# A change to a kernel

A Trainium2 kernel in Tile for eight cores. Each change is traced through the code before it is run; then its result is given, and at the end why.

## The inputs

From the reference program:

~~~python
D_MODEL = 1024
BATCH = 1
SEQ = 256
DEPTH = 2
HEAD_DIM = 64
N_HEADS_DIFF = 8
N_HEADS_MOBA = 8
DIFF_HALF = HEAD_DIM // 2
MOBA_BLOCK = 256
MOBA_TOPK = 3
MOBA_Q_CHUNK = 64
ATTN_Q_BLOCK = 128
GMLP_CHUNK = 128
GMLP_GROUPS = 8
GMLP_WIDTH = 512
CONV_CH = 512
CONV_KERNEL = 31
D_FF = -(-8 * D_MODEL // (3 * 256)) * 256
ROPE_THETA = 10000.0
EPS = 1e-6
N_EVEN = (DEPTH + 1) // 2
N_ODD = DEPTH // 2
EVEN_IN = 3 * N_HEADS_DIFF * HEAD_DIM + 3 * N_HEADS_MOBA * HEAD_DIM
EVEN_OUT = (N_HEADS_DIFF + N_HEADS_MOBA) * HEAD_DIM
ODD_IN = 2 * GMLP_WIDTH + 2 * CONV_CH
ODD_OUT = GMLP_WIDTH + CONV_CH
kernel_name = "hybrid_diffattn_moba_gmlp_conformer_block"
_first_inputs = setup_float32
_narrow_inputs = setup_float32
~~~

The reference program's inputs, by name, type and shape, before any split over the cores:

~~~text
x: bfloat16 [1, 256, 1024]
attn_norm_g: bfloat16 [2, 1024]
ffn_norm_g: bfloat16 [2, 1024]
ffn_w_in: bfloat16 [2, 1024, 5632]
ffn_w_out: bfloat16 [2, 2816, 1024]
even_w_in: bfloat16 [1, 1024, 3072]
even_w_out: bfloat16 [1, 1024, 1024]
diff_q_norm_g: bfloat16 [1, 32]
diff_k_norm_g: bfloat16 [1, 32]
diff_lambda_q1: bfloat16 [1, 32]
diff_lambda_k1: bfloat16 [1, 32]
diff_lambda_q2: bfloat16 [1, 32]
diff_lambda_k2: bfloat16 [1, 32]
diff_subln_g: bfloat16 [1, 64]
moba_q_norm_g: bfloat16 [1, 64]
moba_k_norm_g: bfloat16 [1, 64]
odd_w_in: bfloat16 [1, 1024, 2048]
odd_b_in: bfloat16 [1, 2048]
odd_w_out: bfloat16 [1, 1024, 1024]
gmlp_ln_g: bfloat16 [1, 512]
gmlp_ln_b: bfloat16 [1, 512]
gmlp_w_s: bfloat16 [1, 8, 128, 128]
gmlp_b_s: bfloat16 [1, 8, 128]
conv_w: bfloat16 [1, 31, 512]
conv_b: bfloat16 [1, 512]
conv_ln_g: bfloat16 [1, 512]
conv_ln_b: bfloat16 [1, 512]
~~~

## The kernel

This version passes the check below. Parts that the changes do not touch are left out, as marked.

~~~python
import math
import numpy as np
import ml_dtypes
import concourse.bass as bass
from concourse import mybir
BF = mybir.dt.bfloat16
F16 = mybir.dt.float16
F32 = mybir.dt.float32
AF = mybir.ActivationFunctionType
ALU = mybir.AluOpType
AX = mybir.AxisListType
G8 = [list(range(8))]
EPS = 1e-6
# ... lines 14 to 16 left out
    A = ("core_a", "core_b", "hbm")
# ... lines 18 to 27 left out
        "conv_ln_g": (None, A),
        "conv_ln_b": (None, A),
    }
def _rope(dim):
    inv = 1.0 / (10000.0 ** (np.arange(0, dim, 2, dtype=np.float32) / np.float32(dim)))
    ang = np.arange(256, dtype=np.float32)[:, None] * inv[None, :].astype(np.float32)
    return np.cos(ang).astype(np.float32), np.sin(ang).astype(np.float32)
# ... lines 35 to 42 stand in the diff
    ET = mybir.EngineType
    with tc.sbuf_pool(name="sb", bufs=1) as sb, tc.psum_pool(name="ps", bufs=1) as ps:
        cnt = [0]
        def T(shape, dt, name):
            cnt[0] += 1
            return sb.tile(shape, dt, name=f"{name}_{cnt[0]}")
        def B(h, bank, dt=F32):
            cnt[0] += 1
            n = 512 if dt == F32 else 1024
            return ps.tile([128, n], dt, name=f"p{bank}{h}_{cnt[0]}", tag=f"{bank}{h}", bufs=1)
        last = {}
        def MM(out, lhsT, rhs, start, stop):
            last["pe"] = PE.matmul(out, lhsT, rhs, start=start, stop=stop)
        def TR(out, in_, ident):
            last["pe"] = PE.transpose(out, in_, ident)
        x_in = ins["x"][0]
        xr = [T([128, 1024], BF, f"xr{h}") for h in range(2)]
# ... lines 60 to 67 stand in the diff
        mneg, mnegT = mneg2[:, 128:256], mnegT2[:, 128:256]
        lamv = T([128, 4, 32], BF, "lamv")
        xres = T([128, 2, 128], BF, "xres")
        wo = [T([128, 8, 128], BF, f"wo{l}") for l in range(2)]
        sg = T([64, 1], BF, "sg")
        gown = T([128, 3], BF, "gown")
        fi = [T([128, 8, 2, 352], BF, f"fi{l}") for l in range(2)]
# ... lines 75 to 81 left out
        idn = np.eye(128, dtype=np.float32)
        c16 = np.zeros((128, 704), np.float32)
        msk = np.where(np.arange(128)[None, :] <= np.arange(128)[:, None], 0.0, NEG)
        c16[:, 128:256] = msk
        c16[:, 384:512] = msk.T
        c16[:, 512:640] = np.triu(np.ones((128, 128)))
        c16[:, 640:704] = np.tile(np.eye(64), (2, 1))
# ... lines 89 to 94 stand in the diff
            if depth and len(thr) >= depth:
                tc.add_manual_dep(i.ins, thr[-depth].ins.name, SYNC, reason="bounded loads in flight")
            if gate is not None:
                tc.add_manual_dep(i.ins, gate.ins.name, SYNC, reason="load placed beside arithmetic")
            thr.append(i)
        def load_start():
            A.dma_start(out=xr[0][:], in_=x_in[0:128, :])
            pid = SP.partition_id()
# ... lines 103 to 123 stand in the diff
        def load_xres(pid):
            load(xres[:], x_in.rearrange("(h p) c -> p h c", p=128)[:, :, bass.ds(pid * 128, 128)])
        def load_sg():
            load(sg[:], ins["diff_subln_g"][0].rearrange("(p o) -> p o", o=1))
        def load_wo(l, nm, **kw):
            for j in range(2):
                load(wo[l][64 * j:64 * j + 64], ins[nm][0, 512 * j:512 * j + 512].rearrange("(r p) c -> p r c", p=64), **kw)
        def load_gown(pid, **kw):
            load(gown[:, 0:2], ins["ffn_norm_g"].rearrange("l p -> p l")[bass.ds(pid * 128, 128), :], **kw)
            load(gown[:, 2:3], ins["attn_norm_g"][1].rearrange("(p o) -> p o", o=1)[bass.ds(pid * 128, 128), :], **kw)
        def load_fi(l, gu, k0, n, pid, **kw):
            src = ins["ffn_w_in"][l].rearrange("(k p) c -> p k c", p=128)
            load(fi[l][:, k0:k0 + n, gu, :], src[:, k0:k0 + n, bass.ds(pid * 352 + 2816 * gu, 352)], **kw)
        def load_fo(l, j, **kw):
            n = (128, 128, 96)[j]
            load(fo[l][0:n, j, :], ins["ffn_w_out"][l, 128 * j:128 * j + n, :], **kw)
        def load_ow(j, pid, **kw):
# ... lines 141 to 146 stand in the diff
            load(bsv[:], ins["gmlp_b_s"][0, 0].rearrange("(p o) -> p o", o=1))
            load(ob[:], ins["odd_b_in"].rearrange("o (g c) -> o g c", g=4)[0:1, :, bass.ds(pid * 64, 64)].partition_broadcast(128))
            for j, nm in enumerate(("gmlp_ln_g", "gmlp_ln_b", "conv_ln_g", "conv_ln_b", "conv_b")):
                load(lnp[:, j, :], ins[nm][0:1, :].partition_broadcast(128))
        epsc = T([128, 1], F32, "eps")
        epsr = T([128, 1], F32, "epsr")
        eps2 = T([128, 2], F32, "eps2")
        nhalf = T([128, 2], F32, "nhalf")
        ones = T([128, 128], BF, "ones")
        wz = T([128, 512], BF, "wz")
# ... lines 157 to 168 stand in the diff
        def setup0():
            for m in (1.0, 4.0):
                V.memset(eps8[m][:], m * EPS / 8)
            V.memset(wz[:], 0.0)
            V.memset(epsc[:], EPS)
            V.memset(epsr[:], EPS ** 0.5)
            V.memset(eps2[:, 0:1], 4 * EPS)
            V.memset(eps2[:, 1:2], EPS)
            V.memset(nhalf[:], -0.5)
# ... lines 178 to 212 stand in the diff
            ls = T([128, 2], F32, "ls")
            PL.tensor_mul(lt[:], lamv[:, 0:4:2, :], lamv[:, 1:4:2, :])
            for j in range(2):
                A.activation(lj[:, j, :], lt[:, j, :], AF.Copy, accum_out=ls[:, j:j + 1])
            le = st[0]["le"] = T([128, 2], F32, "le")
            A.activation(le[:], ls[:], AF.Exp)
        def lam_setup2():
            le = st[0]["le"]
            PL.tensor_sub(nlam[:], le[:, 1:2], le[:, 0:1])
            PL.tensor_scalar_add(nlam[:], nlam[:], -(0.8 - 0.6 * math.exp(0.0)))
        sgc = T([128, 1], F32, "sgc")
        def small_setup():
            PL.memset(sgc[64:128], 1.0)
            PL.tensor_scalar_mul(sgc[0:64], sg[:], 1.0 - (0.8 - 0.6 * math.exp(0.0)))
            PL.tensor_copy(gownf[:], gown[:])
            PL.tensor_copy(cf[:], idb)
        def warm(h, bank, n, cols=512):
            w = B(h, bank)
            for _ in range(n):
                MM(w[:, 0:cols], wz[:, 0:128], wz[:, 0:cols], True, True)
        class Half:
            def __init__(self, rc, n):
                self.rc, self.n = rc, n
            def __getitem__(self, _):
                return self.rc[:, self.n]
        class Cols:
            def __init__(self, al, n):
                self.al, self.n = al, n
            def __getitem__(self, _):
                return self.al[:, :, self.n, :]
        box = {}
        for h in range(2):
            for nm in ("ao", "hxa", "rc0", "hxb", "do", "hxc", "rc1", "al"):
                if nm == "rc1":
                    rc = T([128, 2, 8, 64], BF, f"{nm}{h}")
                    for n in range(2):
                        box[f"{nm}{h}{n}"] = Half(rc, n)
                elif nm == "al":
                    al = T([128, 8, 2, 64], BF, f"{nm}{h}")
                    for n in range(2):
                        box[f"{nm}{h}{n}"] = Cols(al, n)
                else:
                    box[f"{nm}{h}"] = T([128, 8, 128], BF, f"{nm}{h}")
            for nm in ("ssa", "ssb", "ssc"):
                box[f"{nm}{h}"] = T([128, 8, 1], F32, f"{nm}{h}")
# ... lines 258 to 266 left out
        AGP = "R p f -> S p R f"
        st = [{}, {}]
        def transpose_x(h):
            s = st[h]
            s["hT"] = T([128, 8, 128], F16, f"hT{h}")
            s["pa"], s["pb"] = B(h, "a", BF), B(h, "b", BF)
            for k in range(8):
                TR((s["pa"], s["pb"])[k // 4][:, 128 * (k % 4):128 * (k % 4) + 128], xr[h][:, 128 * k:128 * k + 128], idb)
        def evac_x(h, j):
            s = st[h]
            p = (s["pa"], s["pb"])[j][:, 0:512].rearrange("p (k s) -> p k s", k=4)
            V.tensor_mul(s["hT"][:, 4 * j:4 * j + 4, :], p, gaf[:, 4 * j:4 * j + 4].unsqueeze(2).to_broadcast([128, 4, 128]))
        def xstat(h):
            s = st[h]
            junk = T([128, 1024], BF, "junk")
            ss = T([128, 2], F32, "ss")
            A.activation(junk[:], xr[h][:], AF.Square, accum_out=ss[:, 0:1])
# ... lines 284 to 298 stand in the diff
            for k in range(8):
                MM(pv[:, 0:128], s["hT"][:, k, :], wi[:, k, 4:6, :], k == 0, k == 7)
# ... lines 301 to 387 stand in the diff
                MM(s["S"][0][:, 0:512], idb, bm(mneg2, 2), True, False)
                MM(s["S"][1][:, 0:256], idb, mneg2, True, False)
        def scores(h):
# ... lines 391 to 414 stand in the diff
            s["dg"] = T([128, 3, 128], BF, "dg")
            if h == 0:
                V.tensor_reduce(nm[:], s["S"][0][:, 0:384].rearrange("p (m k) -> p m k", m=3), axis=AX.X, op=ALU.max, negate=True)
            else:
                V.tensor_reduce(nm[:, 0:2], s["S"][0][:].rearrange("p (m k) -> p m k", m=2), axis=AX.X, op=ALU.max, negate=True)
        def smax2(h):
            s = st[h]
            nm, dg = s["nm"], s["dg"]
            if h == 0:
                A.activation(dg[:, 2, :], idb, AF.Copy, scale=nm[:, 2:3])
                for m in range(2):
                    V.tensor_scalar_mul(dg[:, m, :], idb, nm[:, m:m + 1])
            else:
                A.activation(dg[:, 1, :], idb, AF.Copy, scale=nm[:, 1:2])
                V.tensor_scalar_mul(dg[:, 0, :], idb, nm[:, 0:1])
                V.tensor_reduce(nm[:, 2:3], s["S"][1][:, 0:256], axis=AX.X, op=ALU.max, negate=True)
                V.tensor_scalar_mul(dg[:, 2, :], idb, nm[:, 2:3])
        def expo(h):
            s = st[h]
            if h == 0:
                s["P"] = T([128, 3, 128], BF, "P0")
                MM(s["E"][0][:, 0:384], ones[:], s["dg"][:].rearrange("p m q -> p (m q)"), False, True)
                A.activation(s["P"][:].rearrange("p m q -> p (m q)"), s["E"][0][:, 0:384], AF.Exp)
            else:
                s["P"] = [T([128, 2, 2, 128], BF, "P1"), T([128, 2, 128], BF, "P2")]
                for b in range(2):
                    MM(s["E"][0][:, 256 * b:256 * b + 256], ones[:], s["dg"][:, 0:2, :].rearrange("p m q -> p (m q)"), False, b == 1)
                for b in range(2):
                    MM(s["E"][1][:, 128 * b:128 * b + 128], ones[:], s["dg"][:, 2, :], False, b == 1)
                A.activation(s["P"][0][:].rearrange("p b m q -> p (b m q)"), s["E"][0][:], AF.Exp)
# ... lines 445 to 451 stand in the diff
                        w = s["P"][:, m, :]
                    else:
                        w = s["P"][0][:, b, m, :] if m < 2 else s["P"][1][:, b, :]
                    MM(po[:, 65 * m:65 * m + 65], w, vt[b][:, m // 2, :], b == 0, b == h)
        def post_a(h):
            s = st[h]
            po = s["po"][:, 0:195].rearrange("p (m d) -> p m d", m=3)
            l1, l2, l3 = (po[:, m, 64:65] for m in range(3))
# ... lines 460 to 467 left out
            s["l"] = (po, l2, l3, ll, rl, zj)
            V.tensor_mul(c[:], l1, nlam[:])
            V.tensor_scalar_mul(ll[:], epsr[:], l1)
            V.tensor_scalar_mul(a1[:], po[:, 0, 0:64], l2)
            V.tensor_scalar(out=ll[:], in0=ll[:], scalar1=l2, scalar2=None, op0=ALU.mult)
            V.scalar_tensor_tensor(out=z[:], in0=po[:, 1, 0:64], scalar=c[:], in1=a1[:], op0=ALU.mult, op1=ALU.add)
        def post_a2(h):
            s = st[h]
            po, l2, l3, ll, rl, zj = s["l"]
            z, es = s["z"], s["es"]
            V.tensor_mul(es[:, 3:4], ll[:], ll[:])
            V.scalar_tensor_tensor(out=zj[:], in0=z[:], scalar=1.0, in1=z[:], op0=ALU.mult, op1=ALU.mult, accum_out=es[:, 0:1])
            V.reciprocal(rl[:], l3)
            A.activation(es[:, 1:2], es[:, 0:1], AF.Ln, scale=1.0 / 64, bias=es[:, 3:4])
            A.activation(es[:, 2:3], es[:, 1:2], AF.Exp, scale=-0.5)
            A.activation(s["o"][:, 64:128], po[:, 2, 0:64], AF.Copy, scale=rl[:])
        def post_b(h):
# ... lines 485 to 487 left out
        def send_o(h, bank):
            s = st[h]
            pt = B(h, bank, BF)
            TR(pt[:, 0:128], s["o"][:], idb)
            s["poT"] = pt
        def send_o2(h, stream):
# ... lines 494 to 496 left out
            if stream == "ao" and h:
                V.tensor_scalar_mul(oT[:], pt[:, 0:128], sgc[:])
            elif stream == "ao":
                A.activation(oT[:], pt[:, 0:128], AF.Copy, scale=sgc[:])
            else:
                V.tensor_copy(oT[:], pt[:, 0:128])
            s["ao"] = gather(f"{stream}{h}", oT[:], AGP)
        def publish_a(h, key, gcol):
# ... lines 505 to 509 left out
        def publish_s(h, key):
# ... lines 511 to 513 left out
            A.activation(s["sqx"][:], px[:, 0:128], AF.Square)
        def publish_x(h, key):
# ... lines 516 to 518 left out
            A.activation(s["xT"][:], px[:, 0:128], AF.Copy)
        def publish_b(h, key):
            s = st[h]
            pss = B(h, "b")
            MM(pss[:, 0:1], s["sqx"][:], ones[:, 0:1], True, True)
            sv = T([128, 1], F32, "sv")
            V.tensor_copy(sv[:], pss[:, 0:1])
            s["ssx"] = gather(f"ss{key}{h}", sv[:], AGP)
        def publish_add(h, key, gcol):
# ... lines 528 to 535 left out
            A.activation(s["sqx"][:], s["xT"][:], AF.Square)
        def rnorm(h, mul):
# ... lines 538 to 540 left out
            V.scalar_tensor_tensor(out=vj[:], in0=s["ssx"][:].rearrange("p r o -> p (r o)"), scalar=mul / 1024,
                                   in1=eps8[mul][:], op0=ALU.mult, op1=ALU.add, accum_out=v[:])
            s["r"] = T([128, 1], F32, "rr")
            PL.tensor_tensor(out=s["r"][:], in0=v[:], in1=nhalf[:, 0:1], op=ALU.pow)
        def out_proj(h, l, res=True):
            s = st[h]
            px = s["px"] = B(h, "a")
            if l == 0:
                MM(px[:, 0:128], xres[:, h, :], idb, True, False)
            elif res:
                MM(px[:, 0:128], cf[:], s["xT"][:], True, False)
            for r in range(8):
                MM(px[:, 0:128], wo[l][:, r, :], s["ao"][:, r, :], not res and r == 0, r == 7)
        FC = ((0, 128), (128, 128), (256, 96))
        def ffn_g(h, l, j):
            s = st[h]
            if j == 0:
                s["pg"] = [B(h, b) for b in ("abc", "cba")[h]]
                s["t1"] = [T([128, n], BF, "t1") for _, n in FC]
            c0, n = FC[j]
            for k in range(8):
                MM(s["pg"][j][:, 0:n], s["hx"][:, k, :], fi[l][:, k, 0, c0:c0 + n], k == 0, k == 7)
        def ffn_r(h):
            s = st[h]
            s["dr"] = T([128, 128], BF, "dr")
            V.tensor_scalar(out=s["dr"][:], in0=idb, scalar1=s["r"][:], scalar2=s["r"][:], op0=ALU.mult, op1=ALU.mult)
        def ffn_gl(h, j):
# ... lines 568 to 570 left out
            A.activation(th[:], s["pg"][j][:, 0:n], AF.Tanh, scale=s["r"][:])
            V.scalar_tensor_tensor(out=s["t1"][j][:], in0=th[:], scalar=1.0, in1=s["pg"][j][:, 0:n], op0=ALU.add, op1=ALU.mult)
        def ffn_t(h, p):
            s = st[h]
            if p == 0:
                s["pt"] = [B(h, "ac"[h]), B(h, "b")]
                for j in range(2):
                    MM(s["pt"][0][:, 128 * j:128 * j + 128], s["t1"][j][:], s["dr"][:], True, True)
            else:
                MM(s["pt"][1][0:96, 0:128], s["t1"][2][:], s["dr"][:], True, True)
        def ffn_t2(h, p):
            s = st[h]
            if p == 0:
                s["tT"] = [T([128, 256], F32, "tT"), T([128, 128], F32, "tTb")]
                A.activation(s["tT"][0][:], s["pt"][0][:, 0:256], AF.Copy)
            else:
                A.activation(s["tT"][1][0:96], s["pt"][1][0:96, 0:128], AF.Copy)
# ... lines 588 to 619 left out
                V.tensor_copy(y, s["py"][0][:])
# ... lines 621 to 665 left out
        def odd_setup_dw():
            cwt = st[0]["cwt"]
            PL.tensor_mul(dw[:], i2.unsqueeze(1).to_broadcast([128, 16, 64]), cwt[:].unsqueeze(2).to_broadcast([128, 16, 64]))
        def odd_setup_b():
            pr = B(1, "d")
            MM(pr[:, 0:1], wmT[:], ones[:, 0:1], True, True)
            rs = T([128, 1], F32, "rsm")
            V.tensor_scalar_mul(rs[:], pr[:, 0:1], 0.5)
            bsf = T([128, 1], F32, "bsf")
            V.tensor_scalar_mul(bsf[:], bsv[:], 0.5)
            V.tensor_scalar(out=Bt[:], in0=lnp[:, 1, :], scalar1=rs[:], scalar2=bsf[:], op0=ALU.mult, op1=ALU.add)
        def odd_setup_c():
            PL.tensor_scalar_mul(g0h[:], lnp[:, 0, :], 0.5)
            PL.tensor_scalar_mul(lnh[:], lnp[:, 2:4, :], 0.5)
            PL.tensor_scalar_mul(cb2[:], lnp[:, 4, :], 2.0)
        def odd_proj(h, k0=0, k1=8):
            s = st[h]
            if k0 == 0:
                s["pp"] = B(h, "a")
            pp = s["pp"]
            for k in range(k0, k1):
                MM(pp[:, 0:256], s["hx"][:, k, :], ow[:, k, :, :], k == 0, k == 7)
        def odd_p(h):
            s = st[h]
            pp, r = s["pp"], s["r"]
            p = s["p"] = [T([128, 128], F32, "podd") for _ in range(2)]
            obf = ob[:].rearrange("p g c -> p (g c)")
            V.scalar_tensor_tensor(out=p[1][:], in0=pp[:, 128:256], scalar=r[:], in1=obf[:, 128:256], op0=ALU.mult, op1=ALU.add)
            t2 = T([128, 64], F32, "t2")
            A.activation(t2[:], p[1][:, 64:128], AF.Tanh, scale=0.5)
            s["t2"] = t2
        def odd_pb(h):
            s = st[h]
            obf = ob[:].rearrange("p g c -> p (g c)")
            V.scalar_tensor_tensor(out=s["p"][0][:], in0=s["pp"][:, 0:128], scalar=s["r"][:], in1=obf[:, 0:128], op0=ALU.mult, op1=ALU.add)
        def odd_p2(h):
# ... lines 702 to 704 left out
            V.scalar_tensor_tensor(out=c2[:], in0=t2[:].unsqueeze(1).to_broadcast([128, 2, 64]), scalar=1.0,
                                   in1=p[1][:, 0:64].unsqueeze(1).to_broadcast([128, 2, 64]), op0=ALU.add, op1=ALU.mult)
        def odd_p3(h):
# ... lines 708 to 710 left out
            A.activation(ga_[:], p[0][:], AF.Square, scale=math.sqrt(0.044715))
            s["ga"] = ga_
        def odd_p4(h):
# ... lines 714 to 716 left out
            V.scalar_tensor_tensor(out=gb_[:], in0=ga_[:], scalar=1.0, in1=p[0][:], op0=ALU.add, op1=ALU.mult)
            s["gb"] = gb_
        def odd_gt(h):
            s = st[h]
            s["gt"] = T([128, 128], F32, "get")
            A.activation(s["gt"][:], s["gb"][:], AF.Tanh, scale=math.sqrt(2.0 / math.pi))
        def odd_ct(h):
            s = st[h]
            pl, pu = B(h, "b", BF), B(h, "c", BF)
            TR(pl[:, 0:128], s["c2"][:].rearrange("p a b -> p (a b)"), idb)
            TR(pu[:, 0:128], s["c2"][:].rearrange("p a b -> p (a b)"), idb)
            t0 = 128 * h
            V.tensor_copy(cbuf[0:64, 30 + t0:158 + t0], pl[0:64, 0:128])
            A.activation(cbuf[64:128, 14 + t0:142 + t0], pu[64:128, 0:128], AF.Copy)
        def odd_gel(h):
# ... lines 732 to 734 left out
            V.scalar_tensor_tensor(out=gl[:], in0=s["gt"][:], scalar=1.0, in1=s["p"][0][:], op0=ALU.add, op1=ALU.mult)
# ... lines 736 to 739 left out
            PL.tensor_mul(s["uG"][:], gl[:, 0:64], g0h[:])
            PL.tensor_mul(s["uB"][:], gl[:, 0:64], Bt[:])
        def odd_conv(h):
            s = st[h]
            t0 = 128 * h
            pc = s["pc"] = B(h, "d")
            for k in range(16):
                MM(pc[:, 0:64], cbuf[:, t0 + k:t0 + k + 128], dw[:, k, :], k == 0, k == 15)
        def odd_cv(h):
# ... lines 749 to 752 left out
            s["rb"] = gather(f"bs{h}", s["bs"][:], "R p g f -> S p g R f")
        def odd_stat(h):
            s = st[h]
            s["mv"] = T([128, 2, 2], F32, "mv")
            for g in range(2):
                V.bn_aggr(out=s["mv"][:, g, :], in_=s["rb"][:, g].rearrange("p a b -> p (a b)"))
            s["rs"] = T([128, 2], F32, "rs")
            ve = T([128, 2], F32, "ve")
            V.tensor_scalar_add(ve[:], s["mv"][:, :, 1], 4 * EPS)
            s["ve"] = ve
            s["yg"] = T([128, 64], F32, "yg")
            V.scalar_tensor_tensor(out=s["yg"][:], in0=s["cv"][:], scalar=s["mv"][:, 1, 0:1], in1=lnh[:, 0, :], op0=ALU.subtract, op1=ALU.mult)
        def odd_sp(h):
            s = st[h]
            PL.tensor_tensor(out=s["rs"][:], in0=s["ve"][:], in1=nhalf[:], op=ALU.pow)
        def odd_fin(h):
            s = st[h]
            z = T([128, 64], BF, "z")
            V.tensor_scalar(out=z[:], in0=s["gl"][:, 64:128], scalar1=s["mv"][:, 0, 0:1], scalar2=s["rs"][:, 0:1], op0=ALU.subtract, op1=ALU.mult)
            s["z1"] = z
        def odd_fin1(h):
# ... lines 774 to 777 left out
            V.scalar_tensor_tensor(out=y[:], in0=s["yg"][:], scalar=s["rs"][:, 1:2], in1=lnh[:, 1, :], op0=ALU.mult, op1=ALU.add)
# ... lines 779 to 781 left out
        def odd_pz(h):
            s = st[h]
            s["pz"] = B(h, "b")
            MM(s["pz"][:, 0:64], wmT[:], s["z1"][:], True, True)
        def odd_fin2(h):
# ... lines 787 to 792 left out
            V.scalar_tensor_tensor(out=o[:, 64:128], in0=yt[:], scalar=1.0, in1=y[:], op0=ALU.add, op1=ALU.mult)
            V.tensor_add(o[:, 0:64], cg[:], s["uB"][:])
        steps = []
        def at(t, fn, *a, **kw):
            steps.append((t, len(steps), lambda: fn(*a, **kw)))
        def both(ts, fn, *a, **kw):
            for h in range(2):
                if ts[h] is not None:
                    at(ts[h], fn, h, *a, **kw)
        env = {}
        def begin():
            env["pid"] = load_start()
            setup0()
        def gains():
# ... lines 807 to 812 stand in the diff
            for gu in range(2):
                for k in range(0, 8, 4):
                    load_fi(0, gu, k, 4, pid)
# ... lines 816 to 827 stand in the diff
                load_wo(1, "odd_w_out", gate=gate)
            elif n == 2:
                for k in range(0, 8, 2):
                    load_fi(1, 0, k, 2, pid, gate=gate)
            elif n == 3:
                for k in range(0, 8, 2):
                    load_fi(1, 1, k, 2, pid, gate=gate)
            else:
                for j in ((0, 2), (1,))[n - 4]:
                    load_fo(1, j, gate=gate)
# ... lines 838 to 936 stand in the diff
                at(u + (0.09, -0.125 if l else -0.195)[h], rnorm, h, 4.0)
                at(u + 0.100, ffn_g, h, l, 0)
                at(u + 0.110, ffn_r, h)
                at(u + 0.125, ffn_gl, h, 0)
                at(u + 0.130, ffn_g, h, l, 1)
                at(u + 0.140, ffn_gl, h, 1)
# ... lines 943 to 961 left out
        at(30.210, out_proj, 1, 0)
        at(30.235, publish_a, 1, "a", 0)
        at(30.262, publish_s, 1, "a")
        at(30.720, publish_x, 1, "a")
        at(30.655, publish_b, 1, "a")
        at(30.656, burst, 1)
        at(30.66, odd_setup_a)
        at(31.136, burst, 2)
# ... lines 970 to 972 left out
        at(31.705, publish_b, 0, "b")
        at(31.707, burst, 3)
# ... lines 975 to 995 left out
        nx(publish_a, 1, "b", 2)
        nx(publish_s, 1, "b")
        nx(odd_stat, 0)
        nx(publish_x, 1, "b")
        nx(odd_sp, 0)
        nx(publish_b, 1, "b")
        nx(burst, 4)
# ... lines 1003 to 1010 left out
        nx(burst, 5)
        nx(odd_p, 1)
        nx(send_o, 0, "c")
        nx(send_o2, 0, "do")
# ... lines 1015 to 1023 left out
        nx(out_proj, 0, 1)
        w(2, 0, "c")
        nx(publish_a, 0, "c", 1)
        nx(publish_s, 0, "c")
        nx(odd_stat, 1)
        nx(publish_x, 0, "c")
        nx(publish_b, 0, "c")
# ... lines 1031 to 1036 left out
        at(50.155, send_o, 1, "c")
        at(50.156, send_o2, 1, "do")
        ffn(50.0, 1)
        at(50.360, out_proj, 1, 1, False)
        at(50.560, publish_add, 1, "c", 1)
        at(50.710, publish_b, 1, "c")
        at(59.0, sum_last, 0)
        at(60.0, sum_last, 1)
        with tc.manual_schedule(engines={ET.PE, ET.Activation, ET.DVE, ET.Pool, ET.SP}):
            with tc.collective(replica_groups=G8, shared_outs=[t[:] for t in box.values()], sems=len(box), stream="all") as cc:
                col["cc"] = cc
                for _, _, fn in sorted(steps, key=lambda s: (s[0], s[1])):
                    fn()
~~~

## The check

Each version is built for the chip and then run in the instruction-level simulator with its race detector on. The run must end, and the outputs must be finite and agree with the reference within bounds. A version can fail by a data race, a semaphore race, a deadlock, NaN or inf, wrong values, a read of memory that it has not written, or a refusal by the build. The simulator fills memory that was never written with NaN and refuses most reads of bytes that still belong to an earlier tile. Tile gives a tile its slot at its first write; tiles of one tag take their slots in the order in which the code first writes them, while other ready work may be reordered; a deadlock over slots is found when the kernel is built. The race detector takes semaphore waits and drains, with what follows from them, as order. Queue order serves between TensorE's matmuls and transposes, except in the row-tile case below; on another engine it does not order a compute instruction's write after an earlier compute instruction's read, whatever the distance. It also counts as data races, when nothing orders them, two engines on one PSUM bank and 32-partition quadrant, reads included; two matmuls from different row tiles of one tiling mode into one bank and quadrant; and two Pool instructions in which different Q7 cores both read or both write the same 16 partitions, the cores being counted from each operand's start partition. A wait on an engine's compute instruction covers its earlier compute instructions. Most reads of SBUF or PSUM bytes last written under another tensor's name are refused, padding included.

## Change 1, to the kernel above

~~~diff
--- before.py
+++ after.py
@@ -35,8 +35,16 @@
 def _tables():
     c32, s32 = _rope(32)
     c64, s64 = _rope(64)
-    t = np.concatenate([c32, -s32, s32, c64, -s64, s64], 1)
-    return np.ascontiguousarray(t.reshape(2, 128, 144).transpose(1, 0, 2).reshape(128, 288).astype(np.float32))
+    t = [np.concatenate([x32, x32, x32, x32, x64, x64], 1).T for x32, x64 in ((c32, c64), (s32, s64))]
+    t = np.stack(t, 1).reshape(128, 2, 2, 128)
+    return np.ascontiguousarray(t.transpose(0, 2, 1, 3).reshape(128, 512).astype(np.float32))
+def _rotate():
+    p = np.zeros((128, 128), np.float32)
+    for o, w in ((0, 16), (32, 16), (64, 32)):
+        for j in range(w):
+            p[o + w + j, o + j] = -1.0
+            p[o + j, o + w + j] = 1.0
+    return p.astype(np.float16)
 def kernel(tc, ins, outs):
     nc = tc.nc
     V, A, PE, PL, SP = nc.vector, nc.scalar, nc.tensor, nc.gpsimd, nc.sync
@@ -60,8 +68,9 @@
         idt = T([128, 128], BF, "idt")
         idb = idt[:]
         wi = T([128, 8, 6, 64], BF, "wi")
-        gn = T([128, 192], BF, "gn")
-        tab = [T([128, 144], F32, f"tab{h}") for h in range(2)]
+        gr = T([2, 128], BF, "gr")
+        tab = [T([128, 2, 128], F32, f"tab{h}") for h in range(2)]
+        rot = T([128, 128], F16, "rot")
         ga8 = T([8, 128], BF, "ga8")
         cst = T([128, 704], BF, "cst")
         mneg2, mnegT2, triu, i2 = cst[:, 0:256], cst[:, 256:512], cst[:, 512:640], cst[:, 640:704]
@@ -89,6 +98,7 @@
         id_d = nc.inline_tensor(idn.astype(ml_dtypes.bfloat16), name="cid")
         cb_d = nc.inline_tensor(c16.astype(ml_dtypes.bfloat16), name="cbf")
         tab_d = nc.inline_tensor(_tables(), name="ctab")
+        rot_d = nc.inline_tensor(_rotate(), name="crot")
         thr = []
         def load(out, in_, depth=0, gate=None):
             i = SP.dma_start(out=out, in_=in_)
@@ -103,21 +113,23 @@
             A.dma_start(out=idt[:], in_=id_d[:])
             A.dma_start(out=ga8[:], in_=ins["attn_norm_g"][0].rearrange("(k p) -> k p", p=128))
             wsrc = ins["even_w_in"][0].rearrange("(k p) (g c) -> p k g c", p=128, g=6)
-            segs = [0, 3, 1, 4, 2, 5]
+            segs = [1, 4, 0, 3, 2, 5]
             ld = lambda j: load(wi[:, :, j, :], wsrc[:, :, segs[j], bass.ds(pid * 64, 64)])
             ld(0)
-            for o, w, nm in ((0, 32, "diff_q_norm_g"), (32, 32, "diff_k_norm_g"), (64, 64, "moba_q_norm_g"), (128, 64, "moba_k_norm_g")):
-                PL.dma_start(out=gn[:, o:o + w], in_=ins[nm][0:1, :].partition_broadcast(128))
+            for i, c in enumerate("kq"):
+                A.dma_start(out=gr[i:i + 1, 0:64].rearrange("o (m d) -> o m d", m=2),
+                            in_=ins[f"diff_{c}_norm_g"][0:1, :].unsqueeze(1).to_broadcast([1, 2, 32]))
+                A.dma_start(out=gr[i:i + 1, 64:128], in_=ins[f"moba_{c}_norm_g"][0:1, :])
             A.preload_act_table_set("natural_log_exp_and_others")
-            ld(1)
+            for j in range(1, 4):
+                ld(j)
+            load(tab[0][:], tab_d[:, 0:256].rearrange("p (i s) -> p i s", i=2))
+            load(rot[:], rot_d[:])
+            load(cst[:, 0:512], cb_d[:, 0:512])
             load(xr[1][:], x_in[128:256, :])
-            load(tab[0][:], tab_d[:, 0:144])
-            ld(2)
-            ld(3)
-            load(tab[1][:], tab_d[:, 144:288])
             ld(4)
             ld(5)
-            load(cst[:], cb_d[:])
+            load(tab[1][:], tab_d[:, 256:512].rearrange("p (i s) -> p i s", i=2))
             for j, nm in enumerate(("diff_lambda_q1", "diff_lambda_k1", "diff_lambda_q2", "diff_lambda_k2")):
                 load(lamv[:, j, :], ins[nm][0:1, :].partition_broadcast(128))
             return pid
@@ -141,6 +153,7 @@
             osrc = ins["odd_w_in"][0].rearrange("(k p) (g c) -> p k g c", p=128, g=4)
             load(ow[:, :, j, :], osrc[:, :, j, bass.ds(pid * 64, 64)], **kw)
         def load_odd_small(pid):
+            load(cst[:, 512:704], cb_d[:, 512:704])
             load(cw[0:16, 0:64], ins["conv_w"][0, 0:16, :])
             load(cw[0:15, 64:128], ins["conv_w"][0, 16:31, :])
             load(ws[:], ins["gmlp_w_s"][0, 0])
@@ -157,12 +170,14 @@
         gaf = T([128, 8], F32, "gaf")
         idh = T([128, 128], F16, "idh")
         cf = T([128, 128], F32, "cf")
-        qz = [T([128, 3, 128], F16, f"qz{h}") for h in range(2)]
+        qz = [[T([128, 128], F16, f"qz{h}") for _ in range(3)] for h in range(2)]
         kT = T([128, 256], F16, "kT")
+        Bo = T([128, 128], BF, "Bo")
+        Lc = T([128, 128], BF, "Lc")
+        scl = T([128, 1], F32, "scl")
+        gkq = T([128, 2], F32, "gkq")
         vt = [T([128, 2, 65], BF, f"v{h}") for h in range(2)]
         cbuf = T([128, 290], BF, "cbuf")
-        gs = T([128, 192], BF, "gs")
-        CS = [[[T([128, 2, 64], F32, f"CS{h}{i}{k}") for k in range(2)] for i in range(2)] for h in range(2)]
         nlam = T([128, 1], F32, "nlam")
         gownf = T([128, 3], F32, "gownf")
         eps8 = {m: T([128, 8], F32, "eps8") for m in (1.0, 4.0)}
@@ -178,35 +193,17 @@
             V.memset(cw[:], 0.0)
             V.memset(cbuf[:], 0.0)
             V.memset(ones[:], 1.0)
+            V.memset(Bo[:], 0.0)
+            for o, w in ((0, 32), (32, 32), (64, 64)):
+                V.memset(Bo[o:o + w, o:o + w], 1.0)
+            V.memset(Lc[:, 0:64], 32.0)
+            V.memset(Lc[:, 64:128], 64.0)
+            V.memset(scl[0:64], 32 ** -0.5)
+            V.memset(scl[64:128], 1.0 / 8)
             for h in range(2):
                 V.memset(vt[h][:, :, 64:65], 1.0)
-                V.memset(qz[h][:], 0.0)
-        def setup_gs(kind):
-            w, o = ((32, 0), (64, 64))[kind]
-            v = lambda t: t[:, o:o + 2 * w].rearrange("p (q f j) -> p q f j", q=2, f=2)
-            for f in range(2):
-                PL.tensor_copy(v(gs)[:, :, f, :], v(gn)[:, :, 1 - f, :])
-        def setup_cs(h, i, kind, eng):
-            t = tab[h]
-            g = (gn, gs)[i]
-            c = CS[h][i][kind]
-            if kind == 0:
-                for q in range(2):
-                    o = c[:, q, :].rearrange("p (m f j) -> p m f j", m=2, f=2)
-                    g0 = g[:, 32 * q:32 * q + 32].rearrange("p (m f j) -> p m f j", m=1, f=2).to_broadcast([128, 2, 2, 16])
-                    if i == 0:
-                        t0 = t[:, 0:16].rearrange("p (m f j) -> p m f j", m=1, f=1).to_broadcast([128, 2, 2, 16])
-                    else:
-                        t0 = t[:, 16:48].rearrange("p (m f j) -> p m f j", m=1, f=2).to_broadcast([128, 2, 2, 16])
-                    eng.tensor_mul(o, g0, t0)
-            else:
-                o = c[:].rearrange("p q (f j) -> p q f j", f=2)
-                g0 = g[:, 64:192].rearrange("p (q f j) -> p q f j", q=2, f=2)
-                if i == 0:
-                    t0 = t[:, 48:80].rearrange("p (q f j) -> p q f j", q=1, f=1).to_broadcast([128, 2, 2, 32])
-                else:
-                    t0 = t[:, 80:144].rearrange("p (q f j) -> p q f j", q=1, f=2).to_broadcast([128, 2, 2, 32])
-                eng.tensor_mul(o, g0, t0)
+                for m in range(3):
+                    PL.memset(qz[h][m][:], 0.0)
         def lam_setup():
             lt = T([128, 2, 32], F32, "lt")
             lj = T([128, 2, 32], F32, "lj")
@@ -284,15 +281,16 @@
             A.activation(ss[:, 1:2], ss[:, 0:1], AF.Ln, scale=1.0 / 1024, bias=epsc[:])
             s["rx"] = T([128, 1], F32, "rx")
             A.activation(s["rx"][:], ss[:, 1:2], AF.Exp, scale=-0.5)
-            s["e2"] = T([128, 2], F32, "e2")
-            for j, f in enumerate((32 ** 0.5, 8.0)):
-                PL.tensor_scalar(out=s["e2"][:, j:j + 1], in0=ss[:, 0:1], scalar1=f * EPS / 1024, scalar2=f * EPS * EPS, op0=ALU.mult, op1=ALU.add)
-        def qkv(h):
-            s = st[h]
-            pq = s["pq"] = B(h, "c")
-            for q in range(2):
-                for k in range(8):
-                    MM(pq[:, 128 * q:128 * q + 128], s["hT"][:, k, :], wi[:, k, 2 * q:2 * q + 2, :], k == 0, k == 7)
+            e = T([128, 1], F32, "e2")
+            PL.tensor_scalar(out=e[:], in0=ss[:, 0:1], scalar1=EPS / 1024, scalar2=EPS * EPS, op0=ALU.mult, op1=ALU.add)
+            s["De"] = T([128, 128], BF, "De")
+            PL.tensor_scalar_mul(s["De"][:], idb, e[:])
+        def qk(h, i):
+            s = st[h]
+            p = B(h, "ca"[i])
+            s["pkq"] = [*s.get("pkq", ()), p]
+            for k in range(8):
+                MM(p[:, 0:128], wi[:, k, 2 * i:2 * i + 2, :].rearrange("p j c -> p (j c)"), s["hT"][:, k, :], k == 0, k == 7)
         def vproj(h):
             s = st[h]
             pv = s["pv"] = B(h, "d")
@@ -301,87 +299,52 @@
         def vevac(h):
             s = st[h]
             A.activation(vt[h][:, :, 0:64], s["pv"][:, 0:128].rearrange("p (m d) -> p m d", m=2), AF.Copy, scale=s["rx"][:])
-        kd = lambda z, kind: z.rearrange("p (q c) -> p q c", q=2)[:, :, 64 * kind:64 * kind + 64]
-        dv = lambda z, hf: z.rearrange("p q (m d) -> p q m d", m=2)[:, :, :, 16 * hf:16 * hf + 16]
-        mv = lambda z, hf: z[:, :, 32 * hf:32 * hf + 32]
-        def rope_a(h):
-            s = st[h]
-            pq = s["pq"]
-            s["sq"] = T([128, 256], F32, "sq")
-            s["rb"] = [T([128, 2, 64], F32, f"rb{k}") for k in range(2)]
-            A.activation(s["sq"][:], pq[:, 0:256], AF.Square)
-        def rope_a2(h):
-            s = st[h]
-            s["pqs"] = T([128, 256], F32, "pqs")
-            if h == 0:
-                s["pqs"] = [T([128, 2, 64], F32, "pqs")]
-                A.activation(s["pqs"][0][:], kd(s["pq"][:, 0:256], 0), AF.Copy)
-            else:
-                t = T([128, 256], F32, "pqs")
-                A.activation(t[:], s["pq"][:, 0:256], AF.Copy)
-                s["pqs"] = [kd(t[:], 0), kd(t[:], 1)]
-        def rope_ra(h):
-            s = st[h]
-            s["ra"] = [T([128, 2, 64], F32, f"ra{k}") for k in range(2)]
-            for k in range(2):
-                V.tensor_mul(s["ra"][k][:], kd(s["pq"][:, 0:256], k), CS[h][0][k][:])
-        def rope_b(h):
-            s = st[h]
-            s6 = s["s6"] = T([128, 2, 3], F32, "s6")
-            sq2 = s["sq"][:].rearrange("p (q c) -> p q c", q=2)
-            V.reduce_sum(s6[:, :, 0:2], sq2[:, :, 0:64].rearrange("p q (m d) -> p q m d", m=2), axis=AX.X)
-            V.reduce_sum(s6[:, :, 2:3], sq2[:, :, 64:128].unsqueeze(2), axis=AX.X)
-        def rope_c(h):
-            s = st[h]
-            pq, s6 = s["pq"], s["s6"]
-            l6 = T([128, 2, 3], F32, "l6")
-            A.activation(l6[:, :, 0:2], s6[:, :, 0:2], AF.Ln, scale=32 ** -0.5, bias=s["e2"][:, 0:1])
-            A.activation(l6[:, :, 2:3], s6[:, :, 2:3], AF.Ln, scale=1.0 / 8, bias=s["e2"][:, 1:2])
-            s["r6"] = T([128, 2, 3], F32, "r6")
+        def rope_sq(h, i):
+            s = st[h]
+            p = s["pkq"][i]
+            if i == 0:
+                s["sq"] = [T([128, 128], BF, "sq") for _ in range(2)]
+            A.activation(s["sq"][i][:], p[:, 0:128], AF.Square)
+        def rope_ab(h, i):
+            s = st[h]
+            p = s["pkq"][i]
+            if i == 0:
+                s["ab"] = [[T([128, 128], F16, "rab") for _ in range(2)] for _ in range(2)]
+            for j in range(2):
+                V.scalar_tensor_tensor(out=s["ab"][i][j][:], in0=p[:, 0:128], scalar=gkq[:, i:i + 1], in1=tab[h][:, j, :],
+                                       op0=ALU.mult, op1=ALU.mult)
+        def rope_e(h):
+            s = st[h]
+            s["pss"] = B(h, "b")
+            MM(s["pss"][:, 0:256], Lc[:], bm(s["De"][:], 2), True, False)
+        def rope_ss(h, i):
+            s = st[h]
+            MM(s["pss"][:, 128 * i:128 * i + 128], Bo[:], s["sq"][i][:], False, i == 1)
+        def rope_rot(h):
+            s = st[h]
+            s["pr"] = B(h, "c")
+            for i in range(2):
+                o = s["pr"][:, 128 * i:128 * i + 128]
+                MM(o, idh[:], s["ab"][i][0][:], True, False)
+                MM(o, rot[:], s["ab"][i][1][:], False, True)
+        def rope_r(h):
+            s = st[h]
+            l6 = T([128, 256], F32, "l6")
+            A.activation(l6[:], s["pss"][:, 0:256], AF.Ln, scale=scl[:])
+            s["r6"] = T([128, 256], F32, "r6")
             A.activation(s["r6"][:], l6[:], AF.Exp, scale=-0.5)
-        def rope_rb(h):
-            s = st[h]
-            for hf in range(2):
-                PL.tensor_mul(dv(s["rb"][0][:], hf), dv(s["pqs"][0][:], 1 - hf), dv(CS[h][1][0][:], hf))
-            if h == 1:
-                for hf in range(2):
-                    PL.tensor_mul(mv(s["rb"][1][:], hf), mv(s["pqs"][1][:], 1 - hf), mv(CS[h][1][1][:], hf))
-        def rope_rbm(h):
-            s = st[h]
-            for hf in range(2):
-                V.tensor_mul(mv(s["rb"][1][:], hf), mv(kd(s["pq"][:, 0:256], 1), 1 - hf), mv(CS[h][1][1][:], hf))
-        def rope_add(h, k):
-            s = st[h]
-            (V, PL)[h].tensor_add(s["ra"][k][:], s["ra"][k][:], s["rb"][k][:])
         def rope_d(h):
             s = st[h]
-            r6 = s["r6"]
-            s["qk"] = T([128, 256], F16, "qk")
-            qk = s["qk"][:]
-            V.tensor_mul(kd(qk, 0).rearrange("p q (m d) -> p q m d", m=2),
-                         s["ra"][0][:].rearrange("p q (m d) -> p q m d", m=2),
-                         r6[:, :, 0:2].unsqueeze(3).to_broadcast([128, 2, 2, 32]))
-            V.tensor_mul(kd(qk, 1), s["ra"][1][:], r6[:, :, 2:3].to_broadcast([128, 2, 64]))
-        def tq(h):
-            s = st[h]
-            pk, pq = B(h, "a", F16), B(h, "b", F16)
-            TR(pq[:, 0:128], s["qk"][:, 0:128], idh[:])
-            TR(pk[:, 0:128], s["qk"][:, 128:256], idh[:])
-            TR(pk[:, 128:256], s["qk"][:, 0:128], idh[:])
-            s["pqT"], s["pkT"] = pq, pk
-        def tq2(h):
-            s = st[h]
-            pq, pk = s["pqT"], s["pkT"]
-            V.tensor_copy(qz[h][0:32, 0, :], pq[0:32, 0:128])
-            A.activation(kT[:, 128 * h:128 * h + 128], pk[:, 0:128], AF.Copy)
-            V.tensor_copy(qz[h][32:64, 1, :], pq[32:64, 0:128])
-            A.activation(qz[h][64:128, 2, :], pk[64:128, 128:256], AF.Copy)
+            V.tensor_mul(kT[:, 128 * h:128 * h + 128], s["pr"][:, 0:128], s["r6"][:, 0:128])
+            for m, (a, b) in enumerate(MR):
+                V.tensor_mul(qz[h][m][a:b], s["pr"][a:b, 128:256], s["r6"][a:b, 128:256])
+        MR = ((0, 32), (32, 64), (64, 128))
         def bm(t, n):
             return t.unsqueeze(1).to_broadcast([128, n, t.shape[1]])
         def smask(h):
             s = st[h]
             if h == 0:
-                s["S"] = [B(0, "c")]
+                s["S"] = [B(0, "a")]
                 MM(s["S"][0][:, 0:384], idb, bm(mneg, 3), True, False)
             else:
                 s["S"] = [B(1, "c"), B(1, "d")]
@@ -391,24 +354,26 @@
             s = st[h]
             if h == 0:
                 for m in range(3):
-                    MM(s["S"][0][:, 128 * m:128 * m + 128], qz[0][:, m, :], kT[:, 0:128], False, m == 2)
+                    MM(s["S"][0][:, 128 * m:128 * m + 128], qz[0][m][:], kT[:, 0:128], False, m == 2)
             else:
                 for m in range(3):
-                    MM(s["S"][m // 2][:, 256 * (m % 2):256 * (m % 2) + 256], qz[1][:, m, :], kT[:], False, m > 0)
+                    MM(s["S"][m // 2][:, 256 * (m % 2):256 * (m % 2) + 256], qz[1][m][:], kT[:], False, m > 0)
         def scoresT(h):
             s = st[h]
             if h == 0:
-                s["E"] = [B(0, "a")]
+                s["E"] = [B(0, "b")]
                 MM(s["E"][0][:, 0:384], idb, bm(mnegT, 3), True, False)
-                MM(s["E"][0][:, 0:384], kT[:, 0:128], qz[0][:].rearrange("p m q -> p (m q)"), False, False)
+                for m in range(3):
+                    MM(s["E"][0][:, 128 * m:128 * m + 128], kT[:, 0:128], qz[0][m][:], False, False)
             else:
                 s["E"] = [B(1, "a"), B(1, "b")]
                 mt = mnegT2.rearrange("p (b q) -> p b q", b=2).unsqueeze(2)
                 MM(s["E"][0][:, 0:512], idb, mt.to_broadcast([128, 2, 2, 128]), True, False)
                 MM(s["E"][1][:, 0:256], idb, mnegT2, True, False)
-                for b in range(2):
-                    MM(s["E"][0][:, 256 * b:256 * b + 256], kT[:, 128 * b:128 * b + 128], qz[1][:, 0:2, :].rearrange("p m q -> p (m q)"), False, False)
-                    MM(s["E"][1][:, 128 * b:128 * b + 128], kT[:, 128 * b:128 * b + 128], qz[1][:, 2, :], False, False)
+                for m in range(3):
+                    for b in range(2):
+                        o = s["E"][m // 2][:, 256 * b + 128 * m:256 * b + 128 * m + 128] if m < 2 else s["E"][1][:, 128 * b:128 * b + 128]
+                        MM(o, kT[:, 128 * b:128 * b + 128], qz[1][m][:], False, False)
         def smax(h):
             s = st[h]
             nm = s["nm"] = T([128, 3], F32, "nm")
@@ -445,7 +410,7 @@
                 A.activation(s["P"][1][:].rearrange("p b q -> p (b q)"), s["E"][1][:, 0:256], AF.Exp)
         def pvm(h):
             s = st[h]
-            po = s["po"] = B(h, "b" if h == 0 else "c")
+            po = s["po"] = B(h, "c")
             for m in range(3):
                 for b in range(h + 1):
                     if h == 0:
@@ -807,6 +772,11 @@
             pg = B(1, "d", BF)
             TR(pg[:, 0:8], ga8[:], idb[0:8, 0:8])
             V.tensor_copy(gaf[:], pg[:, 0:8])
+        def gains_kq():
+            pg = B(1, "d", BF)
+            TR(pg[:, 0:2], gr[:], idb[0:2, 0:2])
+            V.tensor_copy(gkq[:], pg[:, 0:2])
+            V.tensor_copy(idh[:], idb)
         def loads1():
             pid = env["pid"]
             load_wo(0, "even_w_out")
@@ -816,12 +786,14 @@
                     if gu == 0:
                         (load_sg() if k else load_xres(pid))
             load_gown(pid)
-            for j in range(3):
-                load_fo(0, j)
-            load_odd_small(pid)
         def burst(n):
             pid, gate = env["pid"], last["pe"]
-            if n == 0:
+            if n == 6:
+                for j in range(2):
+                    load_fo(0, j, gate=gate)
+            elif n == 0:
+                load_fo(0, 2, gate=gate)
+                load_odd_small(pid)
                 for j in (3, 2, 0, 1):
                     load_ow(j, pid, gate=gate)
             elif n == 1:
@@ -838,99 +810,88 @@
         W = lambda t, n, h=0, bank="d": at(t, warm, h, bank, n)
         at(8.7, begin)
         W(8.8, 6)
-        at(11.8, transpose_x, 0)
-        at(11.9, gains)
-        W(12.7, 3)
-        at(12.0, xstat, 0)
-        at(13.1, evac_x, 0, 0)
-        at(13.7, evac_x, 0, 1)
-        at(13.8, loads1)
-        at(14.0, setup_gs, 0)
-        at(14.1, transpose_x, 1)
-        at(14.2, xstat, 1)
-        at(14.3, evac_x, 1, 0)
-        at(14.4, evac_x, 1, 1)
-        W(14.5, 2)
-        at(14.15, setup_cs, 0, 1, 0, PL)
-        at(14.18, setup_gs, 1)
-        at(14.19, setup_cs, 0, 1, 1, PL)
-        at(15.0, lambda: V.tensor_copy(idh[:], idb))
-        at(15.1, qkv, 0)
-        at(15.8, setup_cs, 0, 0, 0, V)
-        at(15.81, setup_cs, 0, 0, 1, V)
-        at(16.0, setup_cs, 1, 1, 0, PL)
-        at(16.01, setup_cs, 1, 1, 1, PL)
-        at(16.5, qkv, 1)
-        at(16.65, rope_a, 0)
-        at(16.7, rope_ra, 0)
-        at(16.9, rope_a2, 0)
-        at(17.0, rope_b, 0)
-        at(17.2, rope_rb, 0)
-        at(17.4, rope_a, 1)
-        at(17.45, rope_rbm, 0)
-        W(17.5, 1)
-        at(17.6, rope_c, 0)
-        at(17.75, lam_setup)
-        at(15.82, setup_cs, 1, 0, 0, V)
-        at(15.83, setup_cs, 1, 0, 1, V)
-        at(17.8, rope_add, 0, 1)
-        at(17.9, rope_add, 0, 0)
-        at(18.1, vproj, 0)
-        at(17.7, rope_a2, 1)
-        at(18.2, rope_d, 0)
-        at(18.25, vproj, 1)
-        at(18.3, smask, 0)
-        at(18.4, vevac, 0)
-        at(18.45, rope_rb, 1)
-        at(18.5, tq, 0)
-        at(18.55, rope_b, 1)
-        at(18.8, tq2, 0)
-        at(18.85, rope_ra, 1)
-        at(18.9, vevac, 1)
-        at(19.0, rope_c, 1)
-        at(19.5, scores, 0)
-        at(19.6, scoresT, 0)
-        at(19.7, smax, 0)
-        at(19.75, smax2, 0)
-        at(19.9, lam_setup2)
-        at(19.95, small_setup)
-        W(20.0, 2)
-        at(19.1, rope_add, 1, 0)
-        at(19.15, rope_add, 1, 1)
-        at(20.4, rope_d, 1)
-        at(20.7, expo, 0)
-        at(21.85, tq, 1)
-        at(20.75, smask, 1)
-        at(21.86, tq2, 1)
-        at(21.8, pvm, 0)
-        at(21.9, scores, 1)
-        at(22.0, post_a, 0)
-        at(22.3, scoresT, 1)
-        at(22.5, post_a2, 0)
-        W(22.6, 1)
-        W(23.9, 1, 0, "b")
-        at(22.9, post_b, 0)
-        at(22.7, smax, 1)
-        at(23.3, smax2, 1)
-        at(23.8, send_o, 0, "d")
-        at(24.0, send_o2, 0, "ao")
-        at(24.1, expo, 1)
-        W(24.5, 2)
-        at(25.0, pvm, 1)
-        W(25.1, 1)
-        at(25.15, out_proj, 0, 0)
-        at(25.25, publish_a, 0, "a", 0)
-        W(25.16, 3, 0, "b")
-        at(27.07, burst, 0)
-        at(25.2, post_a, 1)
-        at(25.26, publish_s, 0, "a")
-        at(25.3, post_a2, 1)
-        at(25.265, publish_x, 0, "a")
-        at(25.31, publish_b, 0, "a")
-        at(25.5, post_b, 1)
-        at(26.56, send_o, 1, "c")
-        at(26.7, send_o2, 1, "ao")
-        at(27.8, lambda: A.preload_act_table_set("exp_and_others"))
+        at(11.70, gains)
+        at(11.75, transpose_x, 0)
+        at(11.8, xstat, 0)
+        at(12.5, evac_x, 0, 0)
+        at(13.1, evac_x, 0, 1)
+        at(13.2, loads1)
+        W(12.9, 2)
+        at(13.3, gains_kq)
+        at(13.8, qk, 0, 0)
+        at(13.9, rope_e, 0)
+        W(14.0, 1)
+        at(14.4, rope_sq, 0, 0)
+        at(14.5, rope_ab, 0, 0)
+        at(14.7, qk, 0, 1)
+        at(14.8, rope_ss, 0, 0)
+        W(14.9, 1)
+        at(15.2, rope_sq, 0, 1)
+        at(15.3, rope_ab, 0, 1)
+        at(15.4, rope_ss, 0, 1)
+        at(15.5, rope_r, 0)
+        at(15.6, rope_rot, 0)
+        at(15.7, smask, 0)
+        W(15.8, 2)
+        at(16.5, transpose_x, 1)
+        at(16.51, xstat, 1)
+        at(16.6, rope_d, 0)
+        at(16.7, evac_x, 1, 0)
+        at(17.1, scores, 0)
+        at(17.2, scoresT, 0)
+        at(17.4, smax, 0)
+        at(17.5, smax2, 0)
+        at(17.55, lam_setup)
+        at(17.6, evac_x, 1, 1)
+        at(17.62, vproj, 0)
+        W(17.65, 1)
+        at(17.7, vevac, 0)
+        at(18.3, expo, 0)
+        at(18.4, lam_setup2)
+        at(18.41, small_setup)
+        at(18.9, qk, 1, 0)
+        at(18.91, rope_e, 1)
+        at(18.93, rope_sq, 1, 0)
+        at(19.0, pvm, 0)
+        at(19.05, qk, 1, 1)
+        at(19.1, vproj, 1)
+        at(19.2, rope_ab, 1, 0)
+        at(19.3, post_a, 0)
+        at(19.35, rope_ss, 1, 0)
+        at(19.4, rope_sq, 1, 1)
+        at(19.45, rope_ss, 1, 1)
+        at(19.5, post_a2, 0)
+        at(19.6, rope_ab, 1, 1)
+        at(19.7, rope_r, 1)
+        at(19.8, rope_rot, 1)
+        at(19.85, smask, 1)
+        at(20.0, post_b, 0)
+        at(20.1, send_o, 0, "d")
+        at(20.2, send_o2, 0, "ao")
+        at(19.75, vevac, 1)
+        at(20.3, rope_d, 1)
+        at(20.4, scores, 1)
+        at(20.5, scoresT, 1)
+        at(20.6, smax, 1)
+        at(20.7, smax2, 1)
+        at(20.8, burst, 6)
+        at(20.9, expo, 1)
+        at(21.0, pvm, 1)
+        at(21.1, post_a, 1)
+        at(21.2, post_a2, 1)
+        W(21.3, 1)
+        at(21.4, out_proj, 0, 0)
+        at(21.45, burst, 0)
+        W(21.5, 2, 0, "b")
+        at(21.6, publish_a, 0, "a", 0)
+        at(21.7, publish_s, 0, "a")
+        at(21.8, publish_x, 0, "a")
+        at(21.9, publish_b, 0, "a")
+        at(22.0, post_b, 1)
+        W(22.1, 2, 0, "b")
+        at(22.2, send_o, 1, "c")
+        at(22.3, send_o2, 1, "ao")
+        at(22.4, lambda: A.preload_act_table_set("exp_and_others"))
         def ffn(t, l):
             for h in range(2):
                 u = t + h
~~~

### Trace

1. Hunks in order.
- `_tables`, `_rotate`: a [128,512] table and a ±1 matrix in fp16.
- Tiles: `gn` becomes `gr` [2,128], `tab` becomes [128,2,128] per half, `rot` is new.
- `load_start`: `segs` is reordered, gains go by `A.dma_start`, `cst` is loaded in two parts (512:704 in `load_odd_small`).
- Persistent tiles: `qz` becomes three tiles per half; `Bo`, `Lc`, `scl`, `gkq` are new; `gs`, `CS` go.
- `setup0`: memsets for them; `setup_gs`, `setup_cs` go.
- `xstat`: `e` and `De`. `qkv` becomes `qk`, in bank c (k) then a (q).
- Rope: `rope_sq/ab/e/ss/rot/r/d` replace the old set; pss in b, `pr` in c.
- Scores: S0 in a, E0 in b, po in c for both halves.
- `gains_kq` in d1, `burst(6)`, moved loads, a new timetable.

2. Projection order. `segs = [1, 4, 0, 3, 2, 5]` puts diff k, moba k at j=0,1, diff q, moba q at 2,3, and v at 4,5. `qk(h,0)` takes `wi[:, k, 0:2]`, so k. `gr` rows follow "kq", and `gkq[:, i]` uses the same index. The output is [channel, position], with channels 0:32, 32:64 and 64:128 as the three maps, which match `MR`. `vproj` still reads 4:6.

3. Tables. `x32` is [256,16], four copies give 64; `x64` is [256,32], two give 64. The transpose is [128,256]; the stack gives [p,i,256], the reshape [p,i,h,s], the transpose [p,h,i,s]. Columns 0:256 are half 0, cos then sin, which `"p (i s) -> p i s"` reads.

4. Rotation. A matmul gives lhsT.T @ rhs, so `p[o+w+j, o+j] = -1` yields out[o+j] = -b[o+w+j], and the other entry yields out[o+w+j] = b[o+j]. Old code: first half x0·c − x1·s, second x1·c + x0·s. These agree. The gain is multiplied in before rotation, as the swapped `gs` did.

5. Norm. `e` = EPS·ss/1024 + EPS². `MM(pss, Lc, De twice)` gives 32·e[s] on partitions 0:64 and 64·e[s] on 64:128. `Bo` adds the sum of squares inside each channel group. `Ln(scale=scl)` forms 32^-0.5·(ss+32e), equal to the old ss·32^-0.5 + 32^0.5·e; the 1/8 case likewise. `sq` in bf16 costs relative error near 2^-9 per term before averaging, which is small.

6. Accumulate flags. Does `rope_e` with start over 0:256 leave the bits set for both halves? Yes: it writes all 256 columns, and the two `rope_ss` matmuls add. In `rope_rot`, i=1 starts again in the bank: the PSUM page of the Trainium skill states that only bits are cleared over the bank, not data. Group i=0 is already finished, so columns 0:128 keep their sum. `scores(0)` adds to bits set by `smask` over 0:384. In `scoresT(1)` m=0,1 go to 256b+128m, the order `"p b m q"` that `expo` reads.

7. First writers. `gkq` and `idh` are written by `gains_kq` at 13.3 before `rope_ab` at 14.5 and `rope_rot` at 15.6. `Bo`, `Lc`, `scl` are filled whole in `setup0`: Lc by columns 0:64 and 64:128, scl by partitions. `qz` is zeroed whole on Pool and then written on its own rows. `cst[:, 0:512]` covers `mneg2` and `mnegT2`; `triu` and `i2` come with `load_odd_small` at 21.45, and the printed users are `odd_setup_*`, placed from 30.66. `gr` gets columns 0:64 and 64:128 of both rows. The transpose of [2,128] writes two bf16 elements per partition, one aligned pair.

8. Operand rules. `rope_ab` and `rope_d` have one PSUM tensor input each, with equal start partitions. Pool touches only SBUF: `e`, `De`, `qz`. Matmul outputs are at most 512 columns. bf16 with fp16 operands was already used with hT and wi, only swapped. The source broadcast `[1, 2, 32]` repeats only the source.

9. Space. `CS` (4096 B), `gs` and `gn` (768 B) go, `tab` grows by 896 B, rot/Bo/Lc add 768 B. Per half the rope tiles come to about 3.8 KiB against more than 5 KiB before. The total shrinks.

10. Banks of half 0. a0: pa (read 12.5), pkq[1] (read 15.2, 15.3), S (read 17.4), px at 21.4. b0: pb (13.1), pss (15.5), E (18.3), warm 21.5. c0: pkq[0] (14.4, 14.5), pr (16.6), po at 19.0, last read at 20.0 at the latest. Each last printed read precedes the next writer.

11. d0: `vproj` writes pv at 17.62, `W(17.65, 1)` writes a new d0 tile, and `vevac` reads pv only at 17.7. Does PE wait for ever? The warm matmul waits for that ACT read. ACT before it holds `smax2(0)` and `lam_setup`, which need scores at 17.1 and Pool. Nothing there needs PE work after 17.65. It is a delay, not a cycle.

12. Banks of half 1. a1: pa (16.7), pkq[1] (19.4, 19.6), E[0] at 20.5. b1: pb (17.6), pss (19.7), E[1]. d1: gains, gains_kq, pv (19.75), S[1] at 19.85. c1: pkq[0] (18.93, 19.2), pr at 19.8, S[0] at 19.85, although `rope_d(1)` reads pr at 20.3.

13. Follow c1. PE stops at `smask(1)` until V finishes `rope_d(1)`. V ahead of it holds `post_b(0)` at 20.0, which consumes ACT results of 19.5. `rope_d(1)` needs `r6` from ACT at 19.7 and `pr` from 19.8. ACT then meets `send_o2(0)` at 20.2, which needs `send_o(0)` at 20.1, behind smask on PE. Does V need anything from ACT after 20.2? `send_o2` for "ao" with h=0 takes `A.activation`, not the V branch, so V is not held by it. The loop stays open: V runs rope_d(1), c1 is freed, PE goes on. Had h=0 used the V branch, it would have closed. The bodies of `post_b` and the top of `send_o2` are left out.

14. SP gates. `burst(6)` waits on scoresT(1), `burst(0)` on the last matmul of `out_proj(0, 0)`. That matmul needs the ao0 gather issued at 20.2, ahead of both bursts. Gathers keep their order: ao0, the half-0 publication, ao1. No cycle appears.

15. Shared reads. `rope_sq` on ACT and `rope_ab` on V read one bank of one tile; Tile serializes two engines on a bank within a tensor. Accesses to regions of `cst`, `kT` and `qz` are tracked by Tile too. Removed names (`pqs`, `qk`, `CS`, `gs`, `e2` key) have no remaining printed reader.

16. Weighing. The arithmetic agrees term by term, every operand has a writer, and the two early reuses, d0 at 17.65 and c1 at 19.85, wait on work that needs nothing behind them. The riskiest is c1, closed by `A.activation(oT[:], pt[:, 0:128], AF.Copy, scale=sgc[:])`, which keeps V free to reach `rope_d(1)`. The forecast is a pass; the remaining doubt is a slot deadlock there.

Verdict before the run: it passes the check (chance of passing: 80 in 100).

### Result

The version passed the check.

## Why change 1 passed

A near version deadlocked:

~~~text
concourse.bass_interp.DeadlockException: Deadlock detected!
Tile pd1_148_474 (needed by I-476, InstMatmult from kernel.py::63) is waiting for a slot of tag 'd1' of pool 'ps' (bufs=1); all of that tag's slots are held by pd1_131_425.
If the tiles on a line above must be live at the same time, raise bufs= for their tag or give some of them another tag.
Core 0, ins I-479, InstMatmult from kernel.py::65 deadlocked waiting for instruction I-476, InstMatmult from kernel.py::63 to start in instruction I-479
Core 0, ins I-481, InstActivation from kernel.py::461 deadlocked waiting for instruction I-479, InstMatmult from kernel.py::65 to complete in instruction I-481
[cut]
~~~

From that version to this one (the hunks that bear on the fault; 6 others are left out):

~~~diff
--- before.py
+++ after.py
@@ -865,5 +869,5 @@
         at(20.1, send_o, 0, "d")
         at(20.2, send_o2, 0, "ao")
-        at(20.25, vevac, 1)
+        at(19.75, vevac, 1)
         at(20.3, rope_d, 1)
         at(20.4, scores, 1)
~~~

The fragile point is bank d1 at `smask(1)`. Its `s["S"] = [B(1, "c"), B(1, "d")]` opens a new d1 tile at 19.85. With `bufs=1`, that tile can start only after the last reader of `pv`, written by `vproj(1)` at 19.1. That reader is the ACT copy in `vevac(1)`. This version places it with `at(19.75, vevac, 1)`, ahead of `at(20.2, send_o2, 0, "ao")`, so no ACT work ahead of it depends on `smask(1)`.

In the near version `vevac(1)` stood at 20.25, behind that `send_o2`. The message then reads as a ring. Matmul I-476 waits for the d1 slot held by `pd1_131_425`. I-479, likely the transpose in `send_o(0)`, waits for I-476 to start. Activation I-481, likely the copy in `send_o2(0)`, waits for I-479 to complete. The release of d1, the ACT copy in `vevac(1)`, comes after I-481; this last link is read from the timetable, because the report is cut.

The rule comes from the code and the message: under `tc.manual_schedule` each listed engine (here all five) keeps the written order within the region, and a tag with one buffer makes a new tile wait for the old one's last access, here its last reader. Bank c1 stays safe because its last reader, `rope_d(1)`, runs on V, which the ACT branch of `send_o2(0)` does not hold.

On a chip. No chip run of this version is shown, and a pass in the simulator leaves that open.

The trace in hindsight. The forecast was right. Step 12 held the decisive order, "pv (19.75), S[1] at 19.85", but did not ask what would happen if that ACT read fell behind `send_o2(0)`. Step 13 drew the same ring of PE and ACT around c1, and step 16 named c1 the riskiest; the near run broke at d1, so the pass was reached with the tightest point left unargued. Step 13 rested on the left-out body of `post_b` and the left-out top of `send_o2`. The pass settles the slot-deadlock doubt for this version, for c1 and for d0 at 17.65 alike.

To carry over. When a manual timetable reuses a PSUM tag with one buffer, check that the old tile's last reader stands on its engine ahead of anything that needs matrix work queued behind the new tile's first write.
